# A change to a kernel

A Trainium2 kernel in raw Bass. Each change is traced through the code before it is run; then its result is given, and at the end why.

## The inputs

From the reference program:

~~~python
D_MODEL = 2048
BATCH = 1
SEQ = 256
DEPTH = 1
ATTN_HEAD_DIM = 64
D_ATTN = D_MODEL // 2
N_ATTN_HEADS = D_ATTN // ATTN_HEAD_DIM
ROT_DIM = ATTN_HEAD_DIM // 4
ROPE_THETA = 500000.0
DILATED_PATTERNS = ((128, 1), (512, 4), (2048, 16))
ATTN_BLOCK = 128
SSM_HEAD_DIM = 64
D_SSM = D_MODEL // 2
N_SSM_HEADS = D_SSM // SSM_HEAD_DIM
SSM_GROUPS = 4
SSM_STATE = 128
CONV_WIDTH = 4
SSD_CHUNK = 128
D_CONV = D_SSM + 2 * SSM_GROUPS * SSM_STATE
DT_MIN = 1e-3
DT_MAX = 1e-1
D_MIX = D_ATTN + D_SSM
D_IN = 3 * D_ATTN + D_SSM + D_CONV + N_SSM_HEADS
N_MEM = 256
N_CROSS_HEADS = 4
CROSS_HEAD_DIM = 128
D_CROSS = N_CROSS_HEADS * CROSS_HEAD_DIM
D_FF = 4 * D_MODEL
EPS = 1e-6
PLE_DIM = 256
RMS_EPS = 1e-6
N_HEADS = 16
QK_NOPE_DIM = 128
QK_ROPE_DIM = 64
V_HEAD_DIM = 128
QK_HEAD_DIM = QK_NOPE_DIM + QK_ROPE_DIM
Q_LORA_RANK = 768
KV_LORA_RANK = 512
ROPE_THETA_2 = 10000.0
Q_BLOCK = 128
D_RNN = D_MODEL
RNN_BLOCKS = 16
RNN_BLOCK_DIM = D_RNN // RNN_BLOCKS
LRU_C = 8.0
def setup_inputs(seed=0):
    out = dict(first_inputs(seed))
    for name, value in second_inputs(seed + 1).items():
        if name != "x":
            out[name + "_2"] = value
    return out
def setup_inputs(seed=0):
    import zlib
    import numpy as np
    out = dict(_drawn_inputs(seed))
    spreads = {}
    factors = {'g_q': 4.307,
     'g_k': 3.848,
     'g_attn_out': 3.756,
     'conv_b': 3.072,
     'g_ssm_out': 4.007,
     'g_cross': 8.0,
     'g_mem': 8.0,
     'g_cq': 8.0,
     'g_ck': 8.0,
     'g_mlp': 2.855,
     'b_gate_2': 62.296,
     'q_norm_2': 8.0,
     'kv_norm_2': 5.996,
     'conv_b_2': 41.584,
     'b_rg_a_2': 200.0,
     'b_rg_x_2': 64.0,
     'ple_norm_2': 200.0,
     'w_rg_a_2': 64.0,
     'w_rg_x_2': 7.306,
     'lru_lambda_2': 60.336,
     'ffn_norm_2': 8.0,
     'w_peer_q_2': 4.476,
     'peer_subkeys_2': 4.473,
     'peer_u_2': 4.93,
     'peer_v_2': 4.438,
     'p_2': 6.385,
     'w_ple_gate_2': 8.0,
     'w_ple_proj_2': 6.396}
    for name, (base, spread) in spreads.items():
        noise = np.random.default_rng([zlib.crc32(name.encode()), seed]).standard_normal(out[name].shape)
        drawn = base * np.exp(spread * noise) if base else spread * noise
        out[name] = jnp.asarray(drawn.astype(out[name].dtype))
    for name, factor in factors.items():
        out[name] = (out[name] * factor).astype(out[name].dtype)
    return out
~~~

## The kernel

This version passes the check below. Parts that the changes do not touch are left out, as marked.

~~~python
from contextlib import ExitStack
import numpy as np
import concourse.bass as bass
from concourse import mybir
F32 = mybir.dt.float32
U32 = mybir.dt.uint32
I32 = mybir.dt.int32
R32 = mybir.dt.float32r
ALU = mybir.AluOpType
ACT = mybir.ActivationFunctionType
AXX = mybir.AxisListType.X
NEG = -1e30
# ... lines 13 to 16 left out
NPAIR = 5
# ... lines 18 to 25 left out
LAYERS = [("w_ck", 4, 8, 128, 2, False), ("w_cv", 4, 4, 256, 4, True), ("w_v", 8, 4, 256, 4, True),
# ... lines 27 to 33 left out
          ("w2_out", 16, 8, 128, 2, False), ("w_pq", 16, 8, 128, 2, False), ("w2_pp", 16, 2, 512, 1, False),
          ("w2_pg", 16, 8, 128, 2, False)]
LATE = ("w_ck", "w_out", "w2_ao", "w2_pg")
# ... lines 37 to 42 left out
class Layer:
    def __init__(self, row, unit0, chunk0, done0):
# ... lines 45 to 48 left out
        self.unit0, self.chunk0, self.done0 = unit0, chunk0, done0
# ... lines 50 to 52 left out
    def after(self, unit, j):
        return self.done0 + (unit - self.unit0) * self.per + j + 1
    def done(self, c):
        b, j = divmod(c, self.per)
        return self.after(self.unit0 + self.order.index((b, self.parts - 1)), j)
    def end(self):
        return self.done0 + self.units * self.per
def stream():
    out, u, c, d = {}, 0, 0, 0
    for row in LAYERS:
        a = out[row[0]] = Layer(row, u, c, d)
        u, c, d = u + a.units, c + a.n, a.end()
    return out, u
def counted(items):
    at, out = 0, {}
    for name, n in items:
        out[name] = at
        at += n
    return out
SCORE = counted([("attn", 16), ("ssd", 20), ("ck", 5), ("cross", 4),
                 ("rglru", 16), ("kr", 1), ("mla", 24), ("score", 8)])
# ... lines 74 to 82 stand in the diff
MLAS = [0] + [2 + 3 * (i - 1) for i in range(1, 8)]
MLAH = [1 + 3 * (h // 2) + 2 * (h % 2) - (h == 15) for h in range(16)]
HEAD, EXP = {"attn": 0, "cross": 16, "mla": 20}, {"attn": 0, "mla": 16}
HALF = counted([("attn", 5), ("ssm0", 2), ("ssm1", 2), ("ssm2", 2), ("ssm3", 2), ("q_norm", 4), ("kv_norm", 3)])
RXN = {"mem": 1, "g_mix": 2, "g_cross": 3, "g_mlp": 4, "attn_norm": 5, "ffn_norm": 6, "ple_norm": 7}
NORMED = counted([(n, 16) for n in ("g_mix", "g_cross", "g_mlp", "attn_norm", "ffn_norm", "ple_norm")])
CAUSAL = ((0, 128), (128, 256))
class Engine:
    def __init__(self, e, own=None):
        self.e, self.own, self.n, self.met, self.last = e, own, 0, {}, None
    def wait_ge(self, sem, n):
        if n > self.met.get(id(sem), 0):
            self.met[id(sem)] = n
            self.e.wait_ge(sem, n)
    def prev(self):
        if self.last is not None:
            self.wait_ge(*self.last)
    def done(self, ins, sig=None):
        if sig is None:
            self.n += 1
            sig = (self.own, self.n)
        ins.then_inc(sig[0], 1)
        self.last = sig
# ... lines 106 to 108 left out
def drain(g):
    for _ in g:
# ... lines 111 to 127 left out
def build(nc, A, out):
    ctx = ExitStack()
    with ctx:
# ... lines 131 to 136 left out
        L, NUNITS = stream()
# ... lines 138 to 147 left out
        with nc.sbuf_tensor("HLF", [128, NPAIR, 2 * UNIT], F32) as HLF:
# ... lines 149 to 157 left out
        RS = sb("RS", [128, 2, T])
# ... lines 159 to 162 left out
        NSUM = sb("NSUM", [128, T])
# ... lines 164 to 183 left out
        def tmp(i):
            return TMP[:, i, :].rearrange("p (c t) -> p c t", t=T)
# ... lines 186 to 226 left out
        RA, RI, RM = chunks(17664, 4), chunks(18688, 4), tmp(0)
# ... lines 228 to 238 left out
        ROWS = [big(12288 + 2048 * i, 2048) for i in range(4)] + [HF[:, 0, 0:2048]] + [HLF[:, i, :] for i in range(NPAIR)]
# ... lines 240 to 254 left out
        gathers = []
        for a in range(256):
            gathers.append(us[a])
            while vs and a >= 16 * vs[0][1] + 17 and (256 - len(vs)) * 238 < (a - 17) * 240:
                gathers.append(vs.pop(0))
        gathers += vs
        taken = {g: q for q, g in enumerate(gathers)}
        def by_vector(g):
# ... lines 263 to 271 stand in the diff
            seen[1] += by_vector(g) or halved(g)
# ... lines 273 to 278 stand in the diff
        s_x = [sem(f"x{i}_in") for i in range(4)]
        s_w = [sem(f"raw{i}_in") for i in range(NRAW)]
        s_rg, s_trig, s_mask = sem("w_rg_in"), sem("trig2_in"), sem("mask2_in")
        s_sk, s_p = sem("subkeys_in"), sem("p_in")
        s_row = [sem(f"rows{i}_in") for i in range(5 + NPAIR)]
        s_store = [sem(f"out{i}_stored") for i in range(4)]
        s_hi, s_lo, s_mm = sem("unit_high"), sem("unit_low"), sem("products_done")
# ... lines 286 to 289 left out
        s_square, s_sq, s_nfree = sem("squares_ready"), sem("squares_summed"), sem("norm_free")
# ... lines 291 to 314 left out
        s_vused, s_pused, s_diag, s_gates = sem("rows_used_by_vector"), sem("rows_used_by_tensor"), sem("diagonal"), sem("gates")
# ... lines 316 to 320 left out
        s_psq, s_padd, s_g, s_nsum = sem("squares_to_add"), sem("squares_added"), sem("gpsimd_op"), sem("norm_summed")
# ... lines 322 to 340 left out
        unit_end = [a.after(u, a.per - 1) for a in L.values() for u in range(a.unit0, a.unit0 + a.units)]
        block = ctx.enter_context(nc.Block())
        @block.sync
        def sync(e):
# ... lines 345 to 350 left out
            for u in range(NRAW, NUNITS):
# ... lines 352 to 359 left out
                if u == L["w2_low"].unit0 + 6:
                    e.wait_ge(s_mm, L["w_down1"].end())
# ... lines 362 to 364 left out
                    e.wait_ge(s_ofree, OUTS["attn"] + 16)
                    e.dma_start(con("mask"), A["mask2"]).then_inc(s_mask, 16)
                if u == L["w_pq"].unit0 + 4:
                    e.wait_ge(s_mm, L["w2_out"].end())
                    e.dma_start(SK, A["subkeys"]).then_inc(s_sk, 16)
                if u == L["w2_pp"].unit0 + 4:
                    e.wait_ge(s_mm, L["w_pq"].end())
# ... lines 372 to 378 left out
        def gpsimd(e):
            g = Engine(e, s_g)
            def square_sums(name, m, n=16):
                for c in range(0, n, m):
                    q = PSQ[name] + c // m + 1
                    sq = sq_slot(c, m)
                    g.wait_ge(s_psq, q)
                    for j in range(m):
                        sig = (s_padd, q) if j == m - 1 else None
                        g.prev()
                        if c + j == 0:
                            g.done(e.tensor_copy(NSUM[:, :], sq[:, 0, :]), sig)
                        else:
                            g.done(e.tensor_tensor(NSUM[:, :], NSUM[:, :], sq[:, j, :], ALU.add), sig)
            for i in range(8):
                if i == 0:
                    g.wait_ge(s_mem[0], 16)
                if i == 4:
                    g.wait_ge(s_psq, PSQ["mem"] + 1)
                g.prev()
                if i == 0:
                    g.done(e.tensor_tensor(NSUM[:, :], MEM[:, 0, :], MEM[:, 0, :], ALU.mult))
                elif i < 4:
                    g.done(e.tensor_tensor(RS[:, 0, :], MEM[:, i, :], MEM[:, i, :], ALU.mult))
                    g.prev()
                    g.done(e.tensor_tensor(NSUM[:, :], NSUM[:, :], RS[:, 0, :], ALU.add))
                else:
                    g.done(e.tensor_tensor(NSUM[:, :], NSUM[:, :], tmp(1)[:, i - 4, :], ALU.add),
                           (s_padd, PSQ["mem"] + 1) if i == 7 else None)
            g.wait_ge(s_sq, SQ["mem"] + 1)
            square_sums("g_mix", 1)
            g.wait_ge(s_con, 16)
# ... lines 411 to 416 stand in the diff
                g.wait_ge(s_cqadd, h + 1)
                g.done(e.tensor_tensor(roots, roots, con("minus_half").to_broadcast([128, 2]), ALU.pow), (s_crt, h + 1))
            for name in ("attn_norm", "ffn_norm"):
                square_sums(name, 1)
            e.wait_ge(s_turn, TURN["rows"] + 8)
            for q, (table, n, k) in enumerate(gathers):
                i, h = divmod(n, 8)
                slot, count, before = place[q]
# ... lines 425 to 433 stand in the diff
            square_sums("final", 1, 15)
        @block.tensor
        def tensor(e):
            pe = Engine(e)
# ... lines 438 to 451 left out
            def dense(L, src, evac=None, bg=None, norm=None):
                for u in range(L.unit0, L.unit0 + L.units):
                    block, part = L.order[u - L.unit0]
                    pe.wait_ge(s_lo, u + 1)
                    wh, wl = HL[:, u % NPAIR, 0, :], HL[:, u % NPAIR, 1, :]
                    for j in range(L.per):
# ... lines 458 to 462 left out
                        for k in range(L.K):
                            xh, xl = src(part * L.K + k)
                            first, last = part == 0 and k == 0, part == L.parts - 1 and k == L.K - 1
                            if L.tokens:
# ... lines 467 to 470 left out
                                p = mm(o, xl, wh[:, w], False, last)
                            else:
# ... lines 473 to 475 left out
                                p = mm(o, wl[:, w], xh, False, last)
                        p.then_inc(s_mm, 1)
                        if norm is not None and u == L.unit0:
# ... lines 479 to 483 left out
                    if L.tokens or u < L.unit0 + L.units - 1:
                        step(bg)
            def normed(name):
                def src(k):
                    pe.wait_ge(s_nlo, NORMED[name] + k + 1)
                    return hs[0][:, k, :], hs[1][:, k, :]
                return src
            def cut_by(x, sem, count):
                def src(k):
                    pe.wait_ge(sem, count(k))
                    return x[0][:, k, :], x[1][:, k, :]
                return src
            def ones(n, q, sq, m, first, last):
                if first:
                    pe.wait_ge(s_nfree, n)
                pe.wait_ge(s_square, q + 1)
# ... lines 500 to 507 stand in the diff
                pe.wait_ge(s_rx, n)
                pe.wait_ge(s_tfree, t)
                for i in range(2):
                    p = tr(tr_bank[:, i * 128:i * 128 + 128], row[:, i * 128:i * 128 + 128])
                p.then_inc(s_turn, 1)
            def mem_sum():
                pe.wait_ge(s_con, 16)
                pe.wait_ge(s_padd, PSQ["mem"] + 1)
                mm(norm_bank[:, 0:T], con("ones"), NSUM[:, :], True, False)
                for j in range(2):
                    pe.wait_ge(s_square, SQ["mem"] + j + 1)
                    for k in range(4):
                        p = mm(norm_bank[:, 0:T], con("ones"), tmp(j)[:, k, :], False, j == 1 and k == 3)
                    p.then_inc(s_sq, 1)
            def first():
                for _ in range(9):
                    yield
                columns(KEEP[:, 0, :], RXN["mem"], TURN["mem"])
                yield
                yield
                norm_end("g_mix")
                yield
                yield
                columns(RX, RXN["g_mix"], TURN["rx"])
# ... lines 532 to 534 left out
            def head_rstd(nch, k, q):
                score_free(k)
                pe.wait_ge(s_hsquare, q + 1)
                for c in range(nch):
                    p = mm(score_bank(k)[0:nch, 0:T], con("sel1")[:, 3 - c:3 - c + nch], tmp(1)[:, c, :], c == 0, c == nch - 1)
                p.then_inc(s_score, 1)
            def prepared(G):
                for _ in range(4):
                    yield
                for a in range(2):
                    pe.wait_ge(s_qkr, G + 1)
                    if G + a == 0:
                        pe.wait_ge(s_nfree, NORM["g_mix"] + 1)
# ... lines 548 to 573 left out
            def attn(h):
# ... lines 575 to 608 left out
            def ssd_x(n):
# ... lines 610 to 612 left out
                pe.wait_ge(s_nfree, NORM["attn"] + 1)
# ... lines 614 to 653 left out
                    score_free(k + 1 + c)
                    mm(score_bank(k + 1 + c)[:, 0:T], con("ident")[0:4, c:c + 1].to_broadcast([4, 128]), SM[0:4, 0:T], True,
                       True).then_inc(s_score, 1)
                    yield
# ... lines 658 to 665 stand in the diff
                    yield
            def ssm_norm(g):
                pe.wait_ge(s_free3, TURN3["xst"] + 4)
                yield from rms_steps(f"ssm{g}", 0, [2], 0, 2)
            summed = [False]
            def attn_norm():
# ... lines 672 to 674 left out
                yield from rms_steps("attn", 0, [4, 4], 0, 8)
                attended[1] = True
            def attn_heads():
                live, h, rest = [], 0, 0
                while h < 16 or live:
                    if h < 16 and ready[0] > h // 4 and rest == 0:
                        live.append(attn(h))
# ... lines 682 to 728 left out
            mem = cut_by(memh, s_memlo, lambda k: k + 1)
# ... lines 730 to 758 left out
            def cross(h):
# ... lines 760 to 769 left out
                pe.wait_ge(s_nfree, NORM["g_cross"] + 1)
# ... lines 771 to 801 left out
            for half in range(2):
                dense(L[f"w_up{half}"], normed("g_mlp"), None, None, None if half else lambda: drain(g_sq))
# ... lines 804 to 834 left out
                yield from rms_steps("q_norm", 0, [4, 2], 0, 6)
                yield from rms_steps("kv_norm", 0, [4], 0, 4)
# ... lines 837 to 842 left out
            low = cut_by(cks, s_lowcut, lambda k: (k + 1) // 2 + 5)
# ... lines 844 to 906 left out
            def value(q, n, k, table="v"):
                i, slot, p = n // 8, place[q][0], pturn[q]
# ... lines 909 to 913 left out
                if (n, k) == (8, 0):
                    for c in (13, 14, 15):
                        bank_done(L["w2_pp"], c)
                    pe.wait_ge(s_nfree, NORM["ple_norm"])
                pe.wait_ge(s_diag, p)
                pe.wait_ge(s_row[slot], 16 * place[q][1])
                for b in range(2 if halved((table, n, k)) else 0, 4):
                    end = 14 if i == 0 else 6 if b < 2 else 15
                    m = mm(PS[4 - 4 * i + b][:, :], DIAG[(p - 1) % 4], ROWS[slot][:, 512 * b:512 * b + 512], n % 8 + k == 0,
                           n % 8 == 7 and k == end)
                m.then_inc(s_pused, 1)
            def turned_values(i, j):
                pe.wait_ge(s_acc, 4 * i + 4 if i == 0 else 5 + j)
                if i == 1 and j < 2:
                    pe.wait_ge(s_vused, VTURNS)
# ... lines 929 to 933 left out
            def half_sum(i, j):
                q = SQ["ple_norm"] + 4 * i + j
                pe.wait_ge(s_square, q + 1)
# ... lines 937 to 961 left out
            pe.wait_ge(s_padd, PSQ["final"] + 15)
            pe.wait_ge(s_nfree, NORM["final"])
            mm(norm_bank[:, 0:T], con("ones"), NSUM[:, :], True, False)
            pe.wait_ge(s_psq, PSQ["final"] + 16)
            mm(norm_bank[:, 0:T], con("ones"), sq_slot(15, 1)[:, 0, :], False, True).then_inc(s_nsum, 1)
        @block.scalar
        def scalar(e):
            s = Engine(e, s_a)
            made = [0]
# ... lines 971 to 974 left out
            def act(o, i, f, sig=None, bias=0.0, scale=1.0, acc=None):
                s.prev()
                if acc is not None:
                    s.done(e.activation(o, i, f, bias=bias, scale=scale, accum_out=acc), sig)
                else:
                    s.done(e.activation(o, i, f, bias=bias, scale=scale), sig)
# ... lines 981 to 985 left out
            def high(u):
                if made[0] <= u < NUNITS:
                    made[0] = u + 1
                    n = STREAM[u].shape[1]
                    s.wait_ge(s_w[u % NRAW], 16 * (u // NRAW + 1))
                    if u >= NPAIR:
                        s.wait_ge(s_mm, unit_end[u - NPAIR])
                    copy(HL[:, u % NPAIR, 0, 0:n], RAW[:, u % NRAW, 0:n], (s_hi, u + 1))
# ... lines 994 to 1005 left out
            def squared(name, c, m=1):
                if name == "g_mlp":
                    if c >= 8:
                        s.wait_ge(s_sq, SQ[name] + c - 7)
# ... lines 1010 to 1012 left out
                if c >= 8:
                    s.wait_ge(s_padd, q - 8 // m)
# ... lines 1015 to 1020 left out
            def rstd(name, n, groups, dst, div, sums=s_sq):
                s.wait_ge(sums, groups)
                act(dst, norm_bank[:, 0:T], ACT.Sqrt, (s_nfree, NORM[name] + n + 1), bias=con("eps"), scale=1.0 / div)
            def warm():
                act(WARM[:, :], con("ones")[:, 0:1], ACT.Sqrt)
            def norm_end(name, L=None):
                if L is not None:
                    warm()
                    high(L.unit0 + 4)
                s.wait_ge(s_nlo, NORMED[name] + 16)
                if name == "g_mlp":
                    rstd(name, 0, SQ[name] + 16, RX, 2048)
                else:
                    rstd(name, 0, ADDED[name] + 1, RX, 2048, s_nsum)
# ... lines 1035 to 1093 left out
            def attn(h):
                lo = 64 * (h % 2)
                yield from softmax_head("attn", h, AP_[h % 4], APT, QK[lo:lo + 64, h // 2, :], lo, 64, 3)
            def ssd_pre():
# ... lines 1098 to 1100 left out
                for _ in range(7):
# ... lines 1102 to 1138 left out
            def head_norm(name, src):
                k = SCORE[name]
                head_rstd(src, 4, k, HSQ[name], 128, SM[0:4, 0:T], 4)
                yield
# ... lines 1143 to 1154 stand in the diff
                    s.wait_ge(s_half, half + j + 1)
                    copy(hi[:, c:c + m, :], tmp((j + halves) % 2)[:, 0:m, :], (sem, half + j + 1))
                    yield
                for _ in range(rms_lag(hi.shape[1])):
                    yield
            def ssm_norm(g):
# ... lines 1161 to 1165 left out
                yield from rms_steps(f"ssm{g}", 0, Z[:, 2 * g:2 * g + 2, :], [2], 0, g % 2, 256, HALF[f"ssm{g}"], 1,
                                     mxs[0][:, 2 * g:2 * g + 2, :], s_halfhi, (s_qkr, 4))
            summed = [False]
            def attn_norm():
                while not attended[0]:
                    yield
                yield from rms_steps("attn", 0, QT, [4, 4], 0, 1, 1024, HALF["attn"], 0, mxa[0], s_halfhi,
                                     (s_ofree, OUTS["attn"] + 16))
                attended[1] = True
            def attn_heads():
                live, h, rest = [], 0, 0
                while h < 16 or live:
                    if h < 16 and ready[0] > h // 4 and rest == 0:
                        live.append(attn(h))
# ... lines 1180 to 1233 left out
            for j in range(2):
                if j:
                    s.wait_ge(s_padd, PSQ["mem"] + 1)
# ... lines 1237 to 1244 left out
            def silu(c, m, made, n):
                s.wait_ge(s_conv, made)
# ... lines 1247 to 1252 left out
            def evac_v(c):
                block, i = divmod(c, 2)
                s.wait_ge(s_mm, L["w_v"].done(c))
# ... lines 1256 to 1262 left out
            def evac_qk(c):
                block, i = divmod(c, 2)
                G, a = divmod(block, 2)
                s.wait_ge(s_mm, L["w_qk"].done(c))
# ... lines 1267 to 1270 left out
            def evac_cv(c):
                block, i = divmod(c, 2)
                s.wait_ge(s_mm, L["w_cv"].done(c))
                s.wait_ge(s_tfree, TURN["mem"] + 1)
# ... lines 1275 to 1335 left out
            s.wait_ge(s_mm, L["w_co"].end())
# ... lines 1337 to 1403 left out
            s.wait_ge(s_mm, L["w2_ga"].end())
# ... lines 1405 to 1407 left out
                yield from rms_steps("q_norm", 0, C_Q, [4, 2], 0, 1, 768, HALF["q_norm"], 0, cqs[0], s_halfhi, (s_ys, 4))
                s.wait_ge(s_lowcut, 4)
                yield from rms_steps("kv_norm", 0, CKV, [4], 0, 0, 512, HALF["kv_norm"], 0, cks[0], s_halfhi, (s_ys, 4), 1)
# ... lines 1411 to 1413 left out
            s.wait_ge(s_mm, L["w2_rnn_o"].end())
            bank_done(L["w2_rnn_o"], 15)
            def evac_uq(c):
                s.wait_ge(s_mm, L["w2_uq"].done(c))
                copy(QN[:, c, :] if c < 16 else QP[:, c - 16, :], bank(L["w2_uq"], c)[:, 0:T], sig_bank(L["w2_uq"], c))
            dense(L["w2_uq"], evac_uq)
            def key(L, i):
                def evac(c):
                    s.wait_ge(s_mm, L.done(c))
                    copy(K2[:, 2 * i + c, :], bank(L, c)[:, 0:T], sig_bank(L, c))
                return evac
            def value(L, i):
                def evac(c):
                    s.wait_ge(s_mm, L.done(c))
# ... lines 1428 to 1444 left out
            s.wait_ge(s_mm, L["w2_ao"].end())
# ... lines 1446 to 1479 left out
            def evac_pq(c):
                s.wait_ge(s_mm, L["w_pq"].done(c))
                if c >= 8:
                    s.wait_ge(s_score, SCORE["score"] + c // 2 - 3)
                copy(PQ[:, c % 8, :], bank(L["w_pq"], c)[:, 0:T], sig_bank(L["w_pq"], c))
                pq[0] = c + 1
            dense(L["w_pq"], evac_pq, beside())
            drain(g_sc)
            s.wait_ge(s_mm, L["w_pq"].end())
            s.wait_ge(s_p, 16)
            copy(pin[0], PTF, (s_phi, 1))
            def evac_pr(c):
                s.wait_ge(s_mm, L["w2_pp"].done(c))
                copy(PRJ[:, c, :], bank(L["w2_pp"], c)[:, 0:T], sig_bank(L["w2_pp"], c))
            dense(L["w2_pp"], evac_pr)
            def half_square(i, j):
                s.wait_ge(s_tbf, 4 * i + j + 1)
                if j >= 2:
                    s.wait_ge(s_sq, SQ["ple_norm"] + 4 * i + j - 1)
                act(SQT[j % 2], X[:, 4 * j:4 * j + 4, 128 * i:128 * i + 128], ACT.Square,
                    (s_square, SQ["ple_norm"] + 4 * i + j + 1))
            for q, (table, n, k) in enumerate(gathers):
                g, d, r = gates(n)
                if table == "u" and k == 15:
                    s.wait_ge(s_ext, n + 1)
                    act(g, g, ACT.Exp, (s_gexp, n + 1), acc=r[:, 0:1])
                    s.wait_ge(s_vused, vturn[q])
                    act(d, d, ACT.Gelu_apprx_tanh, (s_gact, n + 1), scale=RXC[:, n // 8:n // 8 + 1])
                if not by_vector(gathers[q]) or halved(gathers[q]):
                    s.wait_ge(s_gates, n + 1)
                    if pturn[q] > 4:
                        s.wait_ge(s_pused, pturn[q] - 4)
                    act(DIAG[(pturn[q] - 1) % 4], con("ident"), ACT.Identity, (s_diag, pturn[q]), scale=g[:, k:k + 1])
# ... lines 1513 to 1518 stand in the diff
            high(pg.unit0)
            high(pg.unit0 + 1)
            for j in range(4):
                if j == 2:
                    high(pg.unit0 + 2)
                half_square(1, j)
                for c in range(4 * j, 4 * j + 4):
                    act(hg[0][:, c, :], X[:, c, :], ACT.Identity, (s_nhi, NORMED["ple_norm"] + c + 1),
                        scale=vec("ple_norm", c))
            s.wait_ge(s_nlo, NORMED["ple_norm"] + 16)
            s.wait_ge(s_sq, SQ["ple_norm"] + 8)
            act(RX, PS[7][:, 0:T], ACT.Sqrt, (s_nfree, NORM["ple_norm"] + 1), bias=con("eps"), scale=1.0 / 2048)
            def evac_pg(c):
                bank_done(L["w2_pg"], c)
# ... lines 1533 to 1536 left out
                squared("final", c)
                act(OUT[:, c, :], X[:, c, :], ACT.Identity, (s_xg, c + 1), scale=vec("final_norm", c))
            high(pg.unit0 + 3)
            high(pg.unit0 + 4)
            dense(pg, evac_pg)
            rstd("final", 0, ADDED["final"] + 1, RS[:, 0, :], 2048, s_nsum)
        @block.vector
        def vector(e):
            v = Engine(e, s_v)
            made = [0]
# ... lines 1547 to 1551 left out
            def ts(o, i, s1, s2, op0, op1=None, sig=None):
                v.prev()
                if s2 is None:
                    v.done(e.tensor_scalar(o, i, s1, None, op0), sig)
                else:
                    v.done(e.tensor_scalar(o, i, s1, s2, op0, op1), sig)
            def tt(o, a, b, op, sig=None):
                v.prev()
                v.done(e.tensor_tensor(o, a, b, op), sig)
            def stt(o, a, s, b, op0, op1, sig=None):
                v.prev()
                v.done(e.scalar_tensor_tensor(out=o, in0=a, scalar=s, in1=b, op0=op0, op1=op1), sig)
            def copy(o, i, sig=None):
                v.prev()
                v.done(e.tensor_copy(o, i), sig)
            def recip(o, i, sig=None):
                v.prev()
                v.done(e.reciprocal(o, i), sig)
            def total(o, i, op, negate=False, sig=None):
                v.prev()
                v.done(e.tensor_reduce(o, i, AXX, op, negate=negate), sig)
            def scan(o, a, b, op0, op1, sig=None):
                v.prev()
                v.done(e.tensor_tensor_scan(o, a, b, 0.0, op0, op1), sig)
            def bank_done(L, c):
                v.wait_ge(*sig_bank(L, c))
            def low(u):
                if made[0] <= u < NUNITS:
                    made[0] = u + 1
                    n = STREAM[u].shape[1]
# ... lines 1582 to 1589 stand in the diff
                    if part == L.parts - 1:
                        for c in range(block * L.per, block * L.per + L.per):
                            if evac is not None:
                                evac(c)
                            have[L.name] = c + 1
                    if L.name == "w_cq":
                        low(u + 3)
                    if L.tokens or u < L.unit0 + L.units - 1:
                        step(bg)
            def scaled(o, L, c, sig=None, rows=128):
                v.wait_ge(s_mm, L.done(c))
                tt(o, bank(L, c)[0:rows, 0:T], RX[0:rows, :], ALU.mult, sig or sig_bank(L, c))
            def normed_low(name, c):
                n = NORMED[name] + c + 1
                hi, lo = hn_of(name)
                v.wait_ge(s_nhi, n)
                stt(lo[:, c, :], X[:, c, :], vec(name, c), hi[:, c, :].bitcast(F32), ALU.mult, ALU.subtract, (s_nlo, n))
            def norm_end(name, L=None):
                normed_low(name, 15)
# ... lines 1609 to 1614 stand in the diff
                v.wait_ge(s_mm, L.done(c))
                tt(X[:, c, :], X[:, c, :], bank(L, c)[:, 0:T], ALU.add, sig_bank(L, c))
            def residual(name, L):
                def evac(c):
                    add_x(L, c)
# ... lines 1620 to 1625 left out
            def first():
                for _ in range(3):
                    yield
                for c in range(8, 15):
                    normed_low("g_mix", c)
                    if c == 14:
                        columns(291, TURN["mem"])
                    yield
                yield
                norm_end("g_mix")
# ... lines 1636 to 1639 left out
                for j, ph in enumerate((0.25, 0.0)):
# ... lines 1641 to 1643 left out
                    ts(TURNS, ANG, float(np.float32(1 / (2 * np.pi))), ph, ALU.mult, ALU.add)
                    ts(TURNS, TURNS, 12582912.0, None, ALU.add)
                    ts(TURNS, TURNS, 12582912.0, None, ALU.subtract)
                    for cst in (6.28125, 0.0019340515136718750, 1.2556659146e-06):
                        stt(ANG, TURNS, -cst, ANG, ALU.mult, ALU.add)
                    ts(ANG, ANG, float(np.float32(ph * 2 * np.pi)), float(np.float32(np.pi)), ALU.add, ALU.min)
# ... lines 1650 to 1709 left out
            def attn(h):
# ... lines 1711 to 1757 left out
            def ssd_head(h):
# ... lines 1759 to 1787 left out
                stt(y, y, vec("d_skip", c)[lo:lo + 64, :], out_bank[lo:lo + 64, 0:T], ALU.mult, ALU.add,
                    (s_ofree, OUTS["ssd"] + h + 1))
                yield
            def head_norm(name, src, n):
                k, g = SCORE[name], SM[:, 299:300]
                tt(g, vec("g_ck"), vec("g_cq"), ALU.mult)
                head_rstd(k, SM[0:4, 0:T], n)
                yield
                for c in range(4):
                    v.wait_ge(s_score, k + 2 + c)
                    stt(src[:, c, :], src[:, c, :], g, score_bank(k + 1 + c)[:, 0:T], ALU.mult, ALU.mult,
# ... lines 1799 to 1808 stand in the diff
                for j in range(len(groups) + lag):
                    if j < len(groups):
                        c0, m = groups[j]
                        buf = tmp((j + halves) % 2)
                        for c in range(m):
                            stt(buf[:, c, :], src[:, c0 + c, :], gain(c0 + c), RS[:, r, :], ALU.mult, ALU.mult,
                                (s_half, half + j + 1) if c == m - 1 else None)
                    i = j - lag
                    if i >= 0:
                        c0, m = groups[i]
                        v.wait_ge(s_halfhi, half + i + 1)
                        tt(lo[:, c0:c0 + m, :], tmp((i + halves) % 2)[:, 0:m, :], hi[:, c0:c0 + m, :].bitcast(F32),
                           ALU.subtract, (sem, j0 + i + 1))
                    yield
            def ssm_norm(g):
# ... lines 1824 to 1829 left out
                yield from rms_steps(f"ssm{g}", 0, Z[:, 2 * g:2 * g + 2, :], 1, g % 2,
                                     lambda c: vec("g_ssm", 2 * g + c), HALF[f"ssm{g}"], 1, hi, lo, s_mxs, 2 * g)
            summed = [False]
            def attn_norm():
                while not attended[0]:
                    yield
                yield from rms_steps("attn", 0, QT, 2, 1, lambda c: vec("g_attn", c), HALF["attn"], 0, *mxa, s_mxa, 0)
                attended[1] = True
            def attn_heads():
                live, h, rest = [], 0, 0
                while h < 16 or live:
                    if h < 16 and ready[0] > h // 4 and rest == 0:
                        live.append(attn(h))
# ... lines 1843 to 1899 left out
            v.wait_ge(s_nfree, NORM["mem"] + 1)
# ... lines 1901 to 1914 left out
            def evac_ck(c):
                v.wait_ge(s_mm, L["w_ck"].done(c))
# ... lines 1917 to 1976 left out
            for half in range(2):
                up, down = L[f"w_up{half}"], L[f"w_down{half}"]
                def evac_up(c):
                    n, buf = 32 * half + c + 1, tmp(c % 2)
                    v.wait_ge(s_mm, up.done(c))
# ... lines 1982 to 2061 left out
                yield from rms_steps("q_norm", 0, C_Q, 2, 1, lambda c: vec("q_norm", c), HALF["q_norm"], 0, *cqs, s_lowcut, 0)
                yield from rms_steps("kv_norm", 0, CKV, 1, 0, lambda c: vec("kv_norm", c), HALF["kv_norm"], 0, *cks, s_lowcut, 4)
                rope2(SCORE["kr"], KR[:, 0, :], (s_kr, 1))
            def evac_yo(c):
                v.wait_ge(s_mm, L["w2_rnn_o"].done(c))
# ... lines 2067 to 2083 left out
            def evac_ao(c):
                v.wait_ge(s_mm, L["w2_ao"].done(c))
# ... lines 2086 to 2148 left out
            def arrived(q):
                slot, count, _ = place[q]
                v.wait_ge(s_row[slot], 16 * count)
                v.prev()
                return ROWS[slot], (s_vused, vturn[q])
            def dot(q, n, k):
                i, h = divmod(n, 8)
                v.wait_ge(s_tfree, TURN["rows"] + 8)
                row, sig = arrived(q)
# ... lines 2158 to 2165 left out
            def value(q, n, k):
                i, h = divmod(n, 8)
                row, sig = arrived(q)
# ... lines 2169 to 2174 left out
                else:
                    v.done(e.scalar_tensor_tensor(out=ACC[:, i, :], in0=row, scalar=c, in1=ACC[:, i, :], op0=ALU.mult,
                                                  op1=ALU.add), sig)
            def joined(i, b):
                v.wait_ge(s_pused, pturn[taken["v", 8 * i + 7, 14 if i == 0 else 6 if b < 2 else 15]])
                o = ACC[:, i, 512 * b:512 * b + 512]
                tt(o, o, PS[4 - 4 * i + b][:, :], ALU.add, (s_acc, 4 * i + b + 1))
            def added(i, j):
                v.wait_ge(s_tb, 4 * i + j + 1)
                x = X[:, 4 * j:4 * j + 4, 128 * i:128 * i + 128]
                tt(x, x, PS[4 + j % 2][:, :].rearrange("p (c t) -> p c t", c=4), ALU.add, (s_tbf, 4 * i + j + 1))
# ... lines 2186 to 2188 left out
            def experts():
# ... lines 2190 to 2192 left out
                for q, (table, n, k) in enumerate(gathers):
# ... lines 2194 to 2208 left out
                    elif by_vector(gathers[q]) or halved(gathers[q]):
# ... lines 2210 to 2214 left out
                        for b in range(4):
                            joined(0, b)
                    if q in (HALF0 + 12, HALF0 + 20):
                        for j in range(2):
# ... lines 2219 to 2224 stand in the diff
                while True:
                    step(g_row)
                    if found[0] == 0 or turns % 2:
                        step(g_ex)
# ... lines 2229 to 2232 left out
            dense(L["w_pq"], evac_pq, beside())
# ... lines 2234 to 2237 left out
            dense(L["w2_pp"], None, g_ex)
            routed[0] = True
            drain(g_ex)
            pg = L["w2_pg"].unit0
            def normed_lows(j):
                for c in range(4 * j, 4 * j + 4):
                    normed_low("ple_norm", c)
# ... lines 2245 to 2248 left out
            low(pg)
# ... lines 2250 to 2252 left out
            low(pg + 1)
            added(1, 3)
            low(pg + 2)
            normed_lows(2)
            normed_lows(3)
            low(pg + 3)
            v.wait_ge(s_nfree, NORM["ple_norm"] + 1)
            recip(RX, RX, (s_rx, RXN["ple_norm"]))
            def evac_pg(c):
                scaled(GT[:, :], L["w2_pg"], c)
                v.wait_ge(s_sig, c + 1)
                tt(PRJ[:, c, :], PRJ[:, c, :], GT[:, :], ALU.mult)
                tt(X[:, c, :], X[:, c, :], PRJ[:, c, :], ALU.add, (s_res, c + 1))
            dense(L["w2_pg"], evac_pg)
            v.wait_ge(s_nfree, NORM["final"] + 1)
# ... lines 2268 to 2308 left out
def kernel(**inp):
# ... lines 2310 to 2346 left out
    low = np.concatenate([w2[:, 768:1280], w2[:, 1280:1344], w2[:, 1280:1344], w2[:, 0:768]], axis=1)
# ... lines 2348 to 2391 left out
~~~

## The check

Each version is built for the chip and then run in the instruction-level simulator with its race detector on. The run must end, and the outputs must be finite and agree with the reference within bounds. A version can fail by a data race, a semaphore race, a deadlock, NaN or inf, wrong values, a read of memory that it has not written, or a refusal by the build. The simulator fills memory that was never written with NaN and refuses most reads of bytes that still belong to an earlier tile.

## Change 1, to the kernel above

~~~diff
--- before.py
+++ after.py
@@ -74,9 +74,9 @@
 TURN = counted([("mem", 1), ("rx", 1), ("attn", 16), ("ssd", 16), ("cross", 4), ("mla", 16), ("rows", 8), ("ffn", 1)])
 TURN3 = counted([("qk", 8), ("acs", 2), ("bt", 1), ("xst", 4)])
 OUTS = counted([("attn", 16), ("ssd", 16), ("cross", 4), ("mla", 16)])
-SQ = counted([("mem", 2), ("attn", 2), ("ssm0", 1), ("ssm1", 1), ("ssm2", 1), ("ssm3", 1), ("g_mlp", 16), ("q_norm", 2), ("kv_norm", 1), ("ple_norm", 8)])
-PSQ = counted([("mem", 1), ("g_mix", 16), ("g_cross", 16), ("attn_norm", 16), ("ffn_norm", 16), ("final", 16)])
-ADDED = counted([(n, 1) for n in ("g_mix", "g_cross", "attn_norm", "ffn_norm", "final")])
+SQ = counted([("mem", 2), ("ssm3", 1), ("g_mlp", 16), ("q_norm", 2), ("kv_norm", 1), ("ple_norm", 8)])
+PSQ = counted([("mem", 1), ("g_mix", 16), ("attn", 2), ("ssm0", 1), ("ssm1", 1), ("ssm2", 1), ("g_cross", 16), ("attn_norm", 16), ("ffn_norm", 16), ("final", 16)])
+ADDED = counted([(n, 1) for n in ("g_mix", "attn", "ssm0", "ssm1", "ssm2", "g_cross", "attn_norm", "ffn_norm", "final")])
 HSQ = counted([("ck", 1)])
 NORM = counted([("mem", 1), ("g_mix", 1), ("attn", 1), ("ssm0", 1), ("ssm1", 1), ("ssm2", 1), ("ssm3", 1), ("g_cross", 1), ("g_mlp", 1), ("attn_norm", 1),
                 ("q_norm", 1), ("kv_norm", 1), ("ffn_norm", 1), ("ple_norm", 1), ("final", 1)])
@@ -263,9 +263,15 @@
             return g[0] == "u" or g[2] % 4 == 3 or (g[1] == 15 and g[2] % 2 == 1)
         def halved(g):
             return g[0] == "v" and g[1] == 15 and g[2] >= 8
+        pair = [5 + (L["w2_pp"].unit0 + i) % NPAIR for i in range(5)]
+        early = [4, pair[4], 0, 1, pair[0], 2, pair[1], 3, pair[2], pair[3]]
+        last = [3, pair[2], pair[3], 4, 0, 1, 2, 3, pair[2], pair[3]]
+        NG = len(gathers)
+        def buffer(q):
+            return q % 4 if q < 16 else early[(q - 16) % 10] if q < NG - 10 else last[q - NG + 10]
         place, used, vturn, pturn, seen = [], [[] for _ in ROWS], [], [], [0, 0]
         for q, g in enumerate(gathers):
-            b = q % 4 if q < 16 else (q + 3) % 5 if q < 26 else (5, 6, 7, 8, 9, 4, 0, 1, 2, 3)[(q - 26) % 10]
+            b = buffer(q)
             place.append((b, len(used[b]) + 1, used[b][-1] if used[b] else None))
             used[b].append(q)
             seen[0] += not by_vector(g) or halved(g)
@@ -273,6 +279,7 @@
             pturn.append(seen[0])
             vturn.append(seen[1])
         PTURNS, VTURNS = seen
+        PG_FREE = max(used[b][-1] for b in (pair[4], pair[0], pair[1]))
         HALF0 = taken["v", 7, 15]
         s_con, s_vec, s_pos = sem("con_in"), sem("vec_in"), sem("positions_in")
         s_mem = [sem(f"mem{i}_in") for i in range(4)]
@@ -411,6 +418,19 @@
             for G in range(4):
                 g.wait_ge(s_gsum, G + 1)
                 g.done(e.tensor_tensor(SS, SS, con("minus_half").to_broadcast([128, 16]), ALU.pow), (s_grt, G + 1))
+            def chunk_sums(name, groups, m):
+                for j in range(groups):
+                    g.wait_ge(s_psq, PSQ[name] + j + 1)
+                    for c in range(m):
+                        sig = (s_padd, PSQ[name] + j + 1) if c == m - 1 else None
+                        if j + c == 0:
+                            continue
+                        g.prev()
+                        g.done(e.tensor_tensor(NSUM[:, :], tmp(0)[:, 0, :] if (j, c) == (0, 1) else NSUM[:, :], tmp(j)[:, c, :],
+                                               ALU.add), sig)
+            chunk_sums("attn", 2, 4)
+            for i in range(3):
+                chunk_sums(f"ssm{i}", 1, 2)
             square_sums("g_cross", 1)
             for h in range(4):
                 roots = den(h)[:, 6:8]
@@ -425,9 +445,13 @@
                 if table == "u" and k == 0:
                     e.wait_ge(s_ext, n + 1)
                 if before is not None:
-                    e.wait_ge(*((s_vused, vturn[before]) if by_vector(gathers[before]) else (s_pused, pturn[before])))
+                    if by_vector(gathers[before]) or halved(gathers[before]):
+                        e.wait_ge(s_vused, vturn[before])
+                    if not by_vector(gathers[before]) or halved(gathers[before]):
+                        e.wait_ge(s_pused, pturn[before])
                 elif slot >= 4:
-                    e.wait_ge(s_mm, L["w_pq" if slot == 4 else "w2_pp"].end())
+                    after = pair.index(slot) if slot > 4 else 4
+                    e.wait_ge(s_mm, unit_end[L["w2_pp"].unit0 + (after if after < 4 else -1)])
                 e.indirect_dma_start(out=ROWS[slot], out_offset=None, in_=A["peer_" + table],
                                      in_offset=bass.IndirectOffsetOnAxis(ap=EX[:, i, 16 * h + k:16 * h + k + 1], axis=0)
                                      ).then_inc(s_row[slot], 16)
@@ -500,8 +524,8 @@
                 for k in range(m):
                     p = mm(norm_bank[:, 0:T], con("ones"), sq[:, k, :], first and k == 0, last and k == m - 1)
                 p.then_inc(s_sq, 1)
-            def norm_end(name):
-                pe.wait_ge(s_padd, PSQ[name] + 16)
+            def norm_end(name, groups=16):
+                pe.wait_ge(s_padd, PSQ[name] + groups)
                 pe.wait_ge(s_nfree, NORM[name])
                 mm(norm_bank[:, 0:T], con("ones"), NSUM[:, :], True, True).then_inc(s_nsum, 1)
             def columns(row, n, t):
@@ -658,8 +682,12 @@
             def rms_steps(name, n, sizes, j0, nch):
                 for j, m in enumerate(sizes):
                     yield
-                    ones(NORM[name] + n, SQ[name] + j0 + j, tmp((j + (name == "kv_norm")) % 2), m, j == 0,
-                         j == len(sizes) - 1)
+                    if name not in PSQ:
+                        ones(NORM[name] + n, SQ[name] + j0 + j, tmp((j + (name == "kv_norm")) % 2), m, j == 0,
+                             j == len(sizes) - 1)
+                if name in PSQ:
+                    yield
+                    norm_end(name, len(sizes))
                 if name == "attn":
                     summed[0] = True
                 for _ in range(len(rms_groups(nch)) + rms_lag(nch)):
@@ -1143,12 +1171,17 @@
                 for c in range(4):
                     yield
             def rms_steps(name, n, src, sizes, j0, r, div, half, halves, hi, sem, war, t0=0):
-                q = SQ[name] + j0
+                sem_sq, q = (s_psq, PSQ[name]) if name in PSQ else (s_square, SQ[name] + j0)
                 for j, m in enumerate(sizes):
-                    act(tmp((j + t0) % 2)[:, 0:m, :], src[:, 4 * j:4 * j + m, :], ACT.Square, (s_square, q + j + 1))
+                    act(tmp((j + t0) % 2)[:, 0:m, :], src[:, 4 * j:4 * j + m, :], ACT.Square, (sem_sq, q + j + 1))
+                    yield
+                if name in PSQ:
                     yield
                 s.wait_ge(*war)
-                rstd(name, n, q + len(sizes), RS[:, r, :], div)
+                if name in PSQ:
+                    rstd(name, n, ADDED[name] + 1, RS[:, r, :], div, s_nsum)
+                else:
+                    rstd(name, n, q + len(sizes), RS[:, r, :], div)
                 if name == "attn":
                     summed[0] = True
                 for j, (c, m) in enumerate(rms_groups(hi.shape[1])):
@@ -1513,6 +1546,11 @@
                 if q in (HALF0 + 12, HALF0 + 20):
                     for j in range(2):
                         half_square(0, j + 2 * (q == HALF0 + 20))
+                if q == PG_FREE + 5:
+                    s.wait_ge(s_vused, max(vturn[p] for p in range(PG_FREE + 1)))
+                    s.wait_ge(s_pused, max(pturn[p] for p in range(PG_FREE + 1)))
+                    for j in range(3):
+                        high(L["w2_pg"].unit0 + j)
             pg = L["w2_pg"]
             s.wait_ge(s_vused, VTURNS)
             s.wait_ge(s_pused, PTURNS)
@@ -1582,8 +1620,13 @@
                     v.wait_ge(s_hi, u + 1)
                     tt(HL[:, u % NPAIR, 1, 0:n], RAW[:, u % NRAW, 0:n], HL[:, u % NPAIR, 0, 0:n].bitcast(F32), ALU.subtract,
                        (s_lo, u + 1))
+            unit = [0]
+            def ahead():
+                if made[0] == unit[0] + 4:
+                    low(made[0])
             def dense(L, evac=None, bg=None):
                 for u in range(L.unit0, L.unit0 + L.units):
+                    unit[0] = u
                     block, part = L.order[u - L.unit0]
                     if L.name != "w_cq" and (L.name != "w2_pp" or u + 3 < L.unit0 + L.units):
                         low(u + 3)
@@ -1609,6 +1652,8 @@
                 if L is not None:
                     low(L.unit0 + 3)
                     low(L.unit0 + 4)
+                else:
+                    ahead()
                 v.wait_ge(s_nfree, NORM[name] + 1)
                 recip(RX, RX, (s_rx, RXN[name]))
             def add_x(L, c):
@@ -1799,10 +1844,11 @@
                         sig_score(k + 1 + c))
                     yield
             def rms_steps(name, n, src, sums, r, gain, half, halves, hi, lo, sem, j0):
-                for _ in range(sums):
+                for _ in range(sums + (name in PSQ)):
                     yield
                 if name == "attn":
                     summed[0] = True
+                ahead()
                 v.wait_ge(s_nfree, NORM[name] + n + 1)
                 recip(RS[:, r, :], RS[:, r, :])
                 groups, lag = rms_groups(lo.shape[1]), rms_lag(lo.shape[1])
@@ -2219,6 +2265,8 @@
                             added(0, j + 2 * (q == HALF0 + 20))
                     if by_vector(gathers[q]):
                         yield
+                    if PG_FREE + 5 < q <= PG_FREE + 8:
+                        low(L["w2_pg"].unit0 + q - PG_FREE - 6)
             g_ex = experts()
             def beside():
                 turns = 0
~~~

### Trace

1. Hunks in the diff's order.
 - Tables: `attn`, `ssm0`–`ssm2` move from `SQ` to `PSQ`/`ADDED`; `ssm3` stays.
 - Placement: `pair`, `early`, `last`, `buffer(q)` choose a `ROWS` slot; `PG_FREE` is new.
 - GpSimd: `chunk_sums` into `NSUM` from `tmp(0)`/`tmp(1)`, signalling `s_padd`.
 - GpSimd: row reuse waits on both `s_vused` and `s_pused` where halved; first use of slots 4–9 waits for a `unit_end`.
 - PE: `norm_end(name, groups)`, and `rms_steps` uses it for names in `PSQ`.
 - Scalar: `rms_steps` signals `s_psq`, waits on `s_nsum`, and yields once more.
 - Scalar: three `high` calls for `w2_pg` at `q == PG_FREE + 5`.
 - Vector: `ahead()` in `norm_end` without a layer and in `rms_steps`; one more yield.
 - Vector: `low` of the three `w2_pg` units at `PG_FREE + 6` to `+8`.

2. Tables. `PSQ`: mem 0, g_mix 1–16, attn 17–18, ssm0 19, ssm1 20, ssm2 21, g_cross from 22. `ADDED`: g_mix 0, attn 1, ssm0–2 at 2–4, g_cross 5. The old `SQ` also required the order attn, ssm0, …, ssm3, and `NORM` still does. GpSimd's program order is g_mix, attn, ssm0–2, g_cross, matching. Remaining `SQ` entries keep their relative order. No printed line still looks up `SQ["attn"]`.

3. `chunk_sums("attn", 2, 4)` by hand. (0,0) has `sig` None and is skipped. (0,1): `NSUM = tmp(0)[0] + tmp(0)[1]`. (0,2) adds; (0,3) adds and signals `s_padd` 18. (1,0)…(1,3) add `tmp(1)`, the last signalling 19. PE waits `PSQ["attn"] + 2` = 19. For ssm0 with m=2, the single operation (0,1) writes `NSUM` and signals 20; PE waits 19+1. All eight (or two) chunks are summed once, with no read of a stale `NSUM`. `g.prev()` puts a semaphore wait between dependent operations, and the operands are SBUF only.

4. May GpSimd overwrite `NSUM` while PE still reads the former sum? The attn sum starts on `s_psq` 18, signalled by a scalar square that follows scalar's g_mix `rstd`, which waited for `s_nsum`. For ssm0, scalar's own `rstd("attn")` on `s_nsum` 2 precedes its square by the semaphore order. PE attaches `s_nsum` to the matmul itself, so it marks completion. The chain is closed.

5. May `tmp(0)` or `tmp(1)` be overwritten before GpSimd has read it? The products go out after vector's wait on `s_nfree`, which follows `rstd`, `s_nsum`, the PE matmul and the final `s_padd`. The next ssm square comes after that same scalar `rstd`. For ssm3 and the kv/q norms the old `ones` path and `s_sq` remain. No gap appears.

6. Generator alignment. PE for attn: three yields, then `norm_end` and `summed` in step 4. Scalar: square, square, an empty step, then `rstd` and `summed` in step 4. Vector: `sums + 1` = 3 yields, then `summed`. For ssm0 each engine shifts by one; for ssm3, outside `PSQ`, none shifts. `norm_end` still waits `s_nfree >= NORM[name]` before writing `norm_bank`, as `ones` did, and its matmul starts with the accumulation flag set.

7. `ahead()`: could vector's `low(u+4)` hang? It waits `s_hi` at u+5; scalar's copy for u+4 needs `unit_end[u-1]`, already reached by PE. Scalar in the same background step waits `s_half` from vector, so it must have issued `high(u+4)` before that step. Scalar's `dense` is not printed. Printed neighbours are consistent with one unit more on scalar: `high(L.unit0 + 4)` in its `norm_end`, and `high` to pg+4 before `dense(pg)` where vector has only reached pg+3. The guard `made[0] == unit[0] + 4` restricts it to the one unit following `low(u+3)`. This stays a residual risk, not a demonstrated cycle.

8. First use of row slots. `w2_pp` has 16 chunks, four per 512-wide unit, thus four units. `pair[4]` is the slot of `pp.unit0 - 1`, the last `w_pq` unit, and is awaited at `unit_end[pp.unit0 - 1]`. `pair[0]` to `pair[3]` wait for units 0 to 3, and slot 4 waits for `w_pq`'s end as before. With `early`: q=16 slot 4, 17 `pair[4]`, 18 slot 0, 20 `pair[0]`, 22 `pair[1]`, 24 `pair[2]`, 25 `pair[3]`. `HLF` pairs hold both halves of a unit, and `s_mm` comes from the unit's last matmul, so those reads are over.

9. Can the earlier gather waits stop PE? Slot 4 already blocked q=16 until `w_pq` ended. In `w2_pp`, vector at unit 0 does `low(u + 3)` before its first step, finishing every pp low; evacuation is scalar's `evac_pr`. A vector stall behind gather 20's wait thus withholds nothing PE needs for units 0–3.

10. Tail placement. Taking 256 u and 256 v entries, NG=512. At q=501 the index is 485%10=5, slot 2; q=500 is `pair[0]`, q=497 `pair[4]`, q=492 `pair[1]`. Then `last`: 502 slot 3, 503 `pair[2]`, 504 `pair[3]`, 505 slot 4, up to 511. `last` contains none of `pair[4]`, `pair[0]`, `pair[1]`. So `PG_FREE` = 500. The `halved` waits now cover both readers wherever a slot repeats.

11. pg units 0, 1, 2 fall in pairs `pair[4]`, `pair[0]`, `pair[1]`, exactly the freed ones. Scalar at q=505 waits for `s_vused` and `s_pused` of everything up to 500, then writes. Does that wait cycle? Scalar has already issued diagonals through 505, and vector's first `low` comes at q=506, after its own use of 500. Vector then waits `s_hi`, which depends only on rows up to 500. The three copies need raw units loaded; `NRAW` is not printed, but the lows of pp are all done. Vector's low half is ordered behind PE by scalar's waits and `s_hi`. The later `high`/`low` calls become no-ops through `made`.

12. Weighing. No printed line gives a race, stale read or wrong sum. The riskiest new access is the pg split into row buffers while gathers continue; `s.wait_ge(s_vused, …)` and `s.wait_ge(s_pused, …)` close it, with `last` avoiding those slots. The remaining doubt is a hang from `ahead()`, depending on unprinted scalar lookahead. A pass is the likelier forecast.

Verdict before the run: it passes the check (chance of passing: 78 in 100).

### Result

The version passed the check. It also gave the right result on a Trainium2 chip.

## Why change 1 passed

A near version failed with a data race:

~~~text
RaceCondition: Single-core race (core 0)
WRITE(HLF) without proper synchronization with prior op READ(HLF) which is DVE instruction #2990, but this WRITE is only synchronized with DVE instructions through #2989. The current op is SDMA packets on SWDGE queue 0 (qPoolDynamic) engines 0,1,2,3,4,5,6,7,8,9,10,11,12,13,14,15 (#511 on engine 0).
[cut]
~~~

From that version to this one:

~~~diff
--- before.py
+++ after.py
@@ -446,5 +446,8 @@
                     e.wait_ge(s_ext, n + 1)
                 if before is not None:
-                    e.wait_ge(*((s_vused, vturn[before]) if by_vector(gathers[before]) else (s_pused, pturn[before])))
+                    if by_vector(gathers[before]) or halved(gathers[before]):
+                        e.wait_ge(s_vused, vturn[before])
+                    if not by_vector(gathers[before]) or halved(gathers[before]):
+                        e.wait_ge(s_pused, pturn[before])
                 elif slot >= 4:
                     after = pair.index(slot) if slot > 4 else 4
~~~

The easiest place to break is the reuse of a `ROWS` slot whose row has two readers. A `halved` row ("v", `n` 15, `k >= 8`) is read by the vector engine and also by `value` on PE. The old one-counter wait covered only one of them. For an even `k`, `by_vector` is false, so only `s_pused` was awaited.

In the earlier kernel the ten-slot rotation protected this: no slot came back within the last ten gathers, where the halved rows lie. `last` repeats three slots: 502 to 509, 503 to 510 and 504 to 511.

The printed condition `a >= 16 * vs[0][1] + 17` asks for `a >= 257` at `n` 15, so those 16 rows end the list. With `k` ascending (that order is left out), gather 504 is `k` 8, in `pair[3]`, an `HLF` row. Gather 511 overwrites it.

The message fits: "SDMA … #511" writes `HLF` against DVE #2990 and is ordered only through #2989. Those are likely the vector reads of 504 and 503; gather 510 waits for the latter. The added `if by_vector(gathers[before]) or halved(gathers[before])` wait on `s_vused` closes it. The rule comes from code and message: await every reader.

The trace in hindsight. The forecast was right. Step 10 decided it, but only in its last sentence, "cover both readers wherever a slot repeats". It did not follow 504 to 511, the one repeat whose former row is halved. Step 12 put the risk on the pg split instead.

The recounts hold: `PSQ` 17–18 for attn, `PG_FREE` 500, slot 2 at 501, `last` from 502. One phrase of step 11 is false if `k` ascends: gather 500 is then `k` 4 of `n` 15, neither `by_vector` nor `halved`, so only PE reads that row and vector has no "own use of 500". The step's conclusion does not need it, because scalar waits on both counters up to 500 before `s_hi`. 

Step 7's "it must have issued" rests on the left-out scalar `dense` and is a guess; step 6 needs the unprinted callers and step 11 the unprinted `NRAW`. The pass settles the hang doubt of step 7 for the simulator, and the correct chip run shows that it finished there too.

To carry over. When a change shortens the distance at which a buffer slot is reused, list every engine that reads each former row, rows split between two engines included, and check that the overwriting DMA waits on each reader's counter, or on one that is itself ordered behind that reader.
